# A change to a kernel

A Trainium2 kernel in Tile. Each change is traced through the code before it is run; then its result is given, and at the end why.

## The inputs

From the reference program:

~~~python
D_MODEL = 1024
BATCH = 1
SEQ = 2048
DEPTH = 1
MIX_WIDTH = D_MODEL
MLSTM_HEADS = 4
MLSTM_WIDTH = MIX_WIDTH // 2
MLSTM_V_DIM = MLSTM_WIDTH // MLSTM_HEADS
MLSTM_QK_DIM = MLSTM_V_DIM // 2
QK_WIDTH = MLSTM_HEADS * MLSTM_QK_DIM
QK_CONV = 4
CHUNK = 64
POOL_WIDTH = MIX_WIDTH - MLSTM_WIDTH
POOL_WINDOWS = (2, 4, 8, 16)
POOL_GROUPS = len(POOL_WINDOWS)
POOL_GROUP_DIM = POOL_WIDTH // POOL_GROUPS
D_FF = 2816
FFN_CONV = 3
EPS = 1e-6
SPLITS = (2 * QK_WIDTH,
          2 * QK_WIDTH + MLSTM_WIDTH,
          2 * QK_WIDTH + 2 * MLSTM_WIDTH,
          2 * QK_WIDTH + 2 * MLSTM_WIDTH + 2 * MLSTM_HEADS)
IN_WIDTH = SPLITS[-1] + POOL_WIDTH
kernel_name = "hymba_mlstm_multiscale_pool_convffn"
_drawn_inputs = setup_inputs
def setup_inputs(seed: int = 0) -> dict:
    key = jax.random.key(seed)
    ks = jax.random.split(key, 16)
    f32 = jnp.float32
    nrm = lambda k, shape, s: (jax.random.normal(k, shape, f32) * s).astype(f32)
    f_bias = jnp.broadcast_to(jnp.linspace(3.0, 6.0, MLSTM_HEADS, dtype=f32), (DEPTH, MLSTM_HEADS))
    b_gates = jnp.concatenate([nrm(ks[3], (DEPTH, MLSTM_HEADS), 0.1),
                               f_bias + nrm(ks[4], (DEPTH, MLSTM_HEADS), 0.1)], axis=-1)
    return {
        "x": nrm(ks[0], (BATCH, SEQ, D_MODEL), 1.0),
        "mix_norm": 1.0 + nrm(ks[1], (DEPTH, D_MODEL), 0.02),
        "w_in": nrm(ks[2], (DEPTH, D_MODEL, IN_WIDTH), D_MODEL ** -0.5),
        "b_gates": b_gates,
        "w_qk_conv": nrm(ks[5], (DEPTH, QK_CONV, 2 * QK_WIDTH), QK_CONV ** -0.5),
        "head_norm": 1.0 + nrm(ks[6], (DEPTH, MLSTM_WIDTH), 0.02),
        "w_pool": nrm(ks[7], (DEPTH, POOL_GROUPS, POOL_GROUP_DIM, POOL_GROUP_DIM), POOL_GROUP_DIM ** -0.5),
        "pool_scale": 1.0 + nrm(ks[8], (DEPTH, POOL_WIDTH), 0.02),
        "w_out": nrm(ks[9], (DEPTH, MIX_WIDTH, D_MODEL), MIX_WIDTH ** -0.5),
        "ffn_norm": 1.0 + nrm(ks[10], (DEPTH, D_MODEL), 0.02),
        "w_up": nrm(ks[11], (DEPTH, D_MODEL, 2 * D_FF), D_MODEL ** -0.5),
        "w_ffn_conv": nrm(ks[12], (DEPTH, FFN_CONV, 2 * D_FF), FFN_CONV ** -0.5),
        "b_ffn_conv": nrm(ks[13], (DEPTH, 2 * D_FF), 0.02),
        "w_down": nrm(ks[14], (DEPTH, D_FF, D_MODEL), D_FF ** -0.5),
        "final_norm": 1.0 + nrm(ks[15], (D_MODEL,), 0.02),
    }
def setup_inputs(seed=0):
    import zlib
    import numpy as np
    out = dict(_drawn_inputs(seed))
    spreads = {}
    factors = {'mix_norm': 3.136,
     'head_norm': 8.0,
     'pool_scale': 5.467,
     'ffn_norm': 4.608,
     'b_ffn_conv': 4.582,
     'final_norm': 2.864}
    for name, (base, spread) in spreads.items():
        noise = np.random.default_rng([zlib.crc32(name.encode()), seed]).standard_normal(out[name].shape)
        drawn = base * np.exp(spread * noise) if base else spread * noise
        out[name] = __import__('jax').numpy.asarray(drawn.astype(out[name].dtype))
    for name, factor in factors.items():
        out[name] = (out[name] * factor).astype(out[name].dtype)
    return out
~~~

## The kernel

This version passes the check below. Parts that the changes do not touch are left out, as marked.

~~~python
from contextlib import ExitStack
import concourse.bass as bass
import concourse.tile as tile
from concourse import mybir
F32 = mybir.dt.float32
F32R = mybir.dt.float32r
BF16 = mybir.dt.bfloat16
AF = mybir.ActivationFunctionType
ALU = mybir.AluOpType
AX = mybir.AxisListType
P = 128
SEQ = 2048
D = 1024
KT = D // P
BT = 512
NB = SEQ // BT
TT = BT // P
H = 4
# ... lines 19 to 21 left out
DFF = 2816
NJ = DFF // P
# ... lines 24 to 26 left out
HALO = 16
EPS = 1e-6
V_MIX = 0
V_FFN = V_MIX + KT
V_FIN = V_FFN + KT
# ... lines 32 to 37 left out
V_N = V_BG + TT * 8
# ... lines 39 to 46 left out
class Sides:
    def __init__(self):
        self.streams = []
    def add(self, steps, every=1):
        s = [steps, every, 0]
        self.streams.append(s)
        return s
    def tick(self):
        for s in list(self.streams):
            s[2] += 1
            if s[2] >= s[1]:
                s[2] = 0
                if next(s[0], self) is self:
                    self.streams.remove(s)
    def finish(self, *which):
        while any(s in self.streams for s in which or list(self.streams)):
# ... lines 63 to 65 left out
def trunk(tc, x, xT, w_in, w_gate, w_pool, w_out, w_up, w_down, vecs, cst, out):
    nc = tc.nc
    pe, act, dve, pool, sp = nc.tensor, nc.scalar, nc.vector, nc.gpsimd, nc.sync
    def f(ap):
        return ap.bitcast(F32)
    def split_h(h, src, scale=None):
        if scale is None:
            act.copy(out=h, in_=src)
        else:
            act.activation(h, src, AF.Copy, scale=scale)
    def split_l(h, l, src, scale=None):
        if scale is None:
            dve.tensor_tensor(out=l, in0=src, in1=f(h), op=ALU.subtract)
        else:
            dve.scalar_tensor_tensor(out=l, in0=src, scalar=scale, in1=f(h), op0=ALU.mult, op1=ALU.subtract)
    def split(h, l, src, scale=None):
        split_h(h, src, scale)
        split_l(h, l, src, scale)
    def products(o, terms, first=True, last=True, on=False):
        n = len(terms)
        for i, ((lh, ll), (rh, rl)) in enumerate(terms):
            pe.matmul(o, lhsT=lh, rhs=rh, start=first and i == 0, stop=False, skip_group_check=on)
            pe.matmul(o, lhsT=lh, rhs=rl, start=False, stop=False, skip_group_check=on)
            pe.matmul(o, lhsT=ll, rhs=rh, start=False, stop=last and i == n - 1, skip_group_check=on)
    def paired_products(outs, terms, first=True):
# ... lines 91 to 93 left out
    def parts(t, *idx):
        return t[(slice(None), 0) + idx], t[(slice(None), 1) + idx]
    sides = Sides()
    tick = sides.tick
    with ExitStack() as ctx:
        con = ctx.enter_context(tc.tile_pool(name="con", bufs=1, side="left"))
# ... lines 100 to 103 left out
        def big():
            return psum.tile([P, 512], F32, tag="big", name="big", bufs=4)
        def bank(shape):
            return psum.tile(shape, F32, tag="mm", name="mm", bufs=2)
        def nbank(shape):
            return psum.tile(shape, F32, tag="num", name="num", bufs=2)
        def exp_ln_tables():
            act.preload_act_table_set("natural_log_exp_and_others")
        def wait(n):
            for _ in range(n):
                yield
# ... lines 115 to 119 left out
        def spread_rsqrt(r, lhs, terms, lags=(2, 1, 0, 1), ring="mm", new=None):
            yield from wait(lags[0])
            slot = yield from take(ring, 2)
            v, y = [(new or bank)([P, BT])[:, 0:r.shape[-1]] for _ in range(2)]
            for i, t in enumerate(terms):
                pe.matmul(v, lhsT=lhs, rhs=t, start=i == 0, stop=i == len(terms) - 1)
            yield from wait(lags[1])
            dve.tensor_scalar(r, v, 1.0 / D, EPS, op0=ALU.mult, op1=ALU.add)
            yield from wait(lags[2])
            act.activation(y, v, AF.Ln, scale=1.0 / D, bias=eps)
            act.activation(y, y, AF.Exp, scale=-0.5)
            act.activation(v, y, AF.Square)
            yield from wait(lags[3])
            dve.scalar_tensor_tensor(out=r, in0=v, scalar=-0.5, in1=r, op0=ALU.mult, op1=ALU.mult)
            dve.scalar_tensor_tensor(out=r, in0=r, scalar=1.5, in1=y, op0=ALU.add, op1=ALU.mult)
            give(slot)
        def rsqrt(ssq, n, scale, tables=False):
# ... lines 137 to 148 left out
        vec = con.tile([P, V_N], F32, name="vec")
        ident = con.tile([P, P], F32, name="ident")
        ones = con.tile([P, 1], F32, name="ones")
        eps = con.tile([P, 1], F32, name="eps")
        ones_r = con.tile([P, P], F32R, name="ones_r")
# ... lines 154 to 158 left out
        sm1 = tc.alloc_tile_pool(name="sm1", bufs=2, side="right", reuse_waits="tile")
        ph1 = tc.alloc_tile_pool(name="ph1", bufs=1, side="right", reuse_waits="tile")
# ... lines 161 to 165 left out
        mix = tc.alloc_tile_pool(name="mix", bufs=1, side="left", reuse_waits="tile")
# ... lines 167 to 187 left out
        def project(op, evacuate, before=None, across=False):
# ... lines 189 to 209 left out
        flags = set()
        def until(*flag):
            while flag not in flags:
                yield
        def need(*flag):
            ticks = 0
            while flag not in flags:
                tick()
                ticks += 1
                assert ticks < 2000, flag
# ... lines 220 to 227 left out
        def take(ring, n=1):
            while (slots := reserve(ring, n)) is None:
                yield
            return slots
# ... lines 232 to 235 left out
        def give(slots, lag=0):
            def later():
                yield from wait(lag)
                given.update(slots)
            if lag:
                sides.add(later())
            else:
                given.update(slots)
# ... lines 244 to 246 left out
        def norm_scale(b):
            sq = sm1.tile([P, TT, 2], F32, tag="nsq", name="nsq")
# ... lines 249 to 255 left out
            if b == 0:
                for t in range(TT):
                    load(ph1.tile([P, 512], F32, tag=f"so{t}", name=f"so{t}"))
                yield from wait(2)
# ... lines 260 to 262 left out
                yield from wait(4)
# ... lines 264 to 268 left out
            else:
# ... lines 270 to 272 left out
                yield from wait(4)
                for n in range(2 * TT):
# ... lines 275 to 280 left out
                    yield from wait(2)
# ... lines 282 to 297 left out
            yield from wait(3)
            slot = yield from take("mm")
# ... lines 300 to 343 left out
        first = x_split(0, range(KT))
# ... lines 345 to 352 left out
        for _ in range(6):
# ... lines 354 to 370 left out
        def setup():
            slot = reserve("tmp", 1)
# ... lines 373 to 388 left out
            yield from wait(8)
# ... lines 390 to 395 left out
            yield from wait(16)
            slot = yield from take("tmp")
            wpr = tmp()[:, 0:512]
            sp.dma_start(wpr, w_pool)
            yield from wait(6)
# ... lines 401 to 412 left out
        state = {}
        def gates(b):
            slot = take_now("mm")
# ... lines 416 to 425 left out
        def conv(b):
            qk = state["qk", b]
            for i in range(4):
# ... lines 429 to 434 left out
                yield from wait(3)
# ... lines 436 to 439 left out
                yield from wait(2)
# ... lines 441 to 443 left out
        def in_phase(b):
            def qk_out(i, o):
# ... lines 446 to 448 left out
                if i == 0:
                    state["qk", b] = ph1.tile([P, 4, BT], F32, tag="qk", name="qk")
# ... lines 451 to 499 left out
        def chain(b):
            nonlocal m_now
            gl = state.pop(("gl", b))
            yield from wait(3)
            yield from until("r", b)
            slot = yield from take("mm")
# ... lines 506 to 523 left out
            yield from wait(4)
# ... lines 525 to 527 left out
            yield from wait(4)
            slot = yield from take("mm")
# ... lines 530 to 532 left out
            bs = sm1.tile([P, TT * H], F32, tag="bs", name="bs")
# ... lines 534 to 537 left out
            yield from wait(4)
            slot = yield from take("mm", 2)
# ... lines 540 to 548 left out
            yield from wait(2)
            slot = yield from take("mm")
# ... lines 551 to 559 left out
            yield from wait(2)
            slot = yield from take("mm")
# ... lines 562 to 579 left out
            yield from wait(2)
            slot = yield from take("mm")
# ... lines 582 to 604 left out
        def chunk(b, c, w):
# ... lines 606 to 633 left out
            yield from wait(3)
            slot = yield from take("mm")
# ... lines 636 to 645 left out
            yield from wait(3)
            slot = yield from take("mm", 2)
# ... lines 648 to 666 left out
            slot = yield from take("num", 2)
# ... lines 668 to 687 left out
        def heads(b):
            for c in range(TT):
                yield from until("pq", b, c)
                yield from until("o", b)
                slot = yield from take("num", 2)
# ... lines 693 to 719 left out
        def pool_sums(b):
            yield from until("u", b)
            yield from until("hs", b)
            for g, win in enumerate(WINDOWS):
                s, m, lo = u[g], 1, HALO - win + 1
                while m < win:
                    lo += m
                    slot = yield from take("tmp")
# ... lines 728 to 743 left out
                yield from wait(3)
                flags.add(("d", b, g))
        def pooling(b):
            if b < NB - 1:
                yield from until("op", b - 1)
            for g in range(4):
# ... lines 750 to 752 left out
                slot = yield from take("num")
# ... lines 754 to 761 left out
                yield from wait(2)
# ... lines 763 to 766 left out
        def heads_out(b):
            yield from until("hs", b)
            hs = [state.pop(("so", b, t)) for t in range(TT)]
            yield from wait(5)
            for h in range(H):
                slot = yield from take("mm")
# ... lines 773 to 778 left out
                yield from wait(2)
# ... lines 780 to 784 left out
        def scale2(b, r, ring):
            slot = yield from take(ring)
# ... lines 787 to 792 left out
        def out_proj(b, at=lambda hf: None):
# ... lines 794 to 799 left out
            def squares(k, o):
                act.activation(o, xr[k], AF.Square)
                yield from wait(2)
                if k == 0:
                    state["ss"] = mix.tile([P, BT], F32, tag="ss", name="ss")
                    dve.tensor_copy(state["ss"], o)
                else:
                    dve.tensor_tensor(out=state["ss"], in0=o, in1=state["ss"], op=ALU.add)
                if k == KT - 1:
                    flags.add(("ss", b))
                    if b < NB - 1:
                        sides.add(scale2(b, state["ss"], "prs"))
                    else:
                        act.dma_start(s2d, state["ss"])
            for hf in range(2):
                def load(k):
                    if k < KT:
                        xr[k] = mix.tile([P, BT], F32, tag="xr", name="xr", bufs=3)
                        sp.dma_start(xr[k], xT[b, k])
                def before(i):
                    if i == 0:
                        at(hf)
# ... lines 822 to 824 left out
                def evacuate(i, o):
# ... lines 826 to 828 left out
                    sides.add(squares(k, o))
                    load(k + 2)
                project(op, evacuate, before)
            flags.add(("op", b))
        flags.add(("op", -1))
        steps = setup()
        next(steps)
        sides.add(steps)
        scales = {0: sides.add(norm_scale(0))}
        for b in range(NB):
            in_phase(b)
            if b == 0:
                mixT += [per.tile([P, 2, BT], F32R, tag=f"mixT{k}", name=f"mixT{k}") for k in range(KT)]
            sides.add(pool_sums(b))
            sides.add(pooling(b))
            if b == 0:
                sides.add(heads_out(b))
            elif b < NB - 1:
                out_proj(b - 1)
                sides.add(heads_out(b))
            else:
                sides.add(heads_out(b))
                out_proj(b - 1)
        ff1 = ff2 = None
# ... lines 853 to 858 stand in the diff
        B_BASE, A_BASE = (0, 72), (28, 50, 100, 122)
        def op_slot(n):
            tag = SLOTS[n % NS]
            return (ff1 if tag[0] == "s" else per).tile([P, 2, 512], F32R, tag=tag, name="s")
        def w_slot(n):
            i = n % NW
            if i < NW1:
                return ff1.tile([P, 2, 512], F32R, tag=f"w{i}", name="w")
            if i < NW1 + 2:
                return per.tile([P, 2, 512], F32R, tag=f"hT{i}", name="w")
            return ff2.tile([P, 2, 512], F32R, tag="w8", name="w")
        up_order = [(0, p) for p in (A11, S1, S2, A12, S3)]
        for j in range(NJ):
            if j + 1 < NJ:
# ... lines 873 to 878 stand in the diff
            n = int(part[1])
            if part[0] == "u":
# ... lines 881 to 888 stand in the diff
        def raw_load(n):
            if n >= len(raw_units):
                return
            u = raw_units[n]
# ... lines 893 to 943 stand in the diff
            while n >= NS and n - NS not in s_used:
                yield
            if n < NS:
                if n >= KT + HOLD:
                    yield from until("op", NB - 1)
        def b_put(hh, p, kk, src):
            n = B_BASE[hh] + (7 * kk + p if hh else 4 * p + kk)
            yield from s_free(n)
            t = op_slot(n)
            split_h(t[:, 0], src)
            yield
            split_l(t[:, 0], t[:, 1], src)
            bs[hh, p, kk] = t
            flags.add(("b", hh, p, kk))
        def b_scale(x, k, r):
            act.activation(x, x, AF.Copy, scale=vec[:, V_FFN + k:V_FFN + k + 1])
            pool.tensor_tensor(out=x, in0=x, in1=r, op=ALU.mult)
        def sub(o, a, b, eng=dve):
            eng.tensor_tensor(out=o, in0=a, in1=b, op=ALU.subtract)
        XS = ((0, 0), (0, 1), (1, 1), (1, 0))
        def b_first():
            rr = [ff1.tile([P, 2, 512], F32, tag=f"w{NW1 - 1}", name="rr")]
            for a in range(2):
                sp.dma_start(rr[0][:, a], r2d[a])
            held = [ff1.tile([P, 2, 512], F32, tag=f"s{HOLD + i}", name="xh") for i in range(6)]
            x = {(i, 2 * n + c): held[2 * m + n][:, c] for m, i in enumerate((0, 1, 3)) for n in range(2) for c in range(2)}
            x.update({(2, kk): x_tile() for kk in range(4)})
            held.clear()
            def load(i):
                kh, a = XS[i]
                for kk in range(4):
                    k = kk + 4 * kh
                    sp.dma_start(x[i, kk], x2d[k // 2][a][:, k % 2])
            def scaled():
                for i, (kh, a) in enumerate(XS):
                    if i + 2 < 4:
                        load(i + 2)
# ... lines 981 to 986 stand in the diff
                        yield
            load(0)
# ... lines 989 to 1008 stand in the diff
                sp.dma_start(rs[a], r2d[2 * hh + a])
            loads = [(kk + 4 * kh, a) for kk in range(4) for kh, a in XS]
            xs = {}
            def load():
                if loads:
                    k, a = loads.pop(0)
                    xs[k, a] = x_tile()
                    sp.dma_start(xs[k, a], x2d[k // 2][2 * hh + a][:, k % 2])
            for _ in range(4):
                load()
            yield from wait(2)
            for kk in range(4):
                ks = [(kk + 4 * kh, a) for kh, a in XS]
                x = [xs.pop(i) for i in ks]
                b11, b12, b22, b21 = x
                for i, (k, a) in enumerate(ks):
                    b_scale(x[i], k, rs[a])
                    if i % 2:
                        yield
                yield from b_put(hh, A11, kk, b11)
                sub(b11, b12, b11)
                yield from b_put(hh, S1, kk, b11)
                sub(b11, b22, b11)
                sub(b12, b22, b12)
                yield from b_put(hh, S2, kk, b11)
                yield from b_put(hh, A12, kk, b21)
                sub(b21, b21, b11)
                yield from b_put(hh, S3, kk, b12)
                yield from b_put(hh, A22, kk, b21)
                yield from b_put(hh, S4, kk, b22)
                del x, b11, b12, b22, b21
                for _ in range(4):
                    load()
                yield
        def a_prep(b):
            hh, a = divmod(b, 2)
            xs = {}
            def load(j):
                if j < NJ:
                    yield from until("st", hh, j)
                    xs[j] = x_tile()
                    sp.dma_start(xs[j], act_d[hh][j][:, a])
            for j in range(4):
                yield from load(j)
            for j in range(NJ):
                n = A_BASE[b] + j
                yield from s_free(n)
                t = op_slot(n)
                x = xs.pop(j)
                split_h(t[:, 0], x)
                yield
                split_l(t[:, 0], t[:, 1], x)
                as_[b, j] = t
                del t, x
                flags.add(("a", b, j))
                yield from load(j + 4)
        def s_stream():
            yield from b_first()
            yield from a_prep(0)
            yield from a_prep(1)
            yield from b_prep(1)
            yield from a_prep(2)
            yield from a_prep(3)
        def at(hf):
            nonlocal ff1
            if hf == 0:
                need("pool", NB - 1)
                need("ho", NB - 1)
                ph1.release()
# ... lines 1078 to 1084 stand in the diff
        need("ss", NB - 1)
        mix.release()
        ff2 = tc.alloc_tile_pool(name="ff2", bufs=1, side="left", reuse_waits="tile")
        w_slot(NW1 + 2)
        halo = ff2.tile([P, 2 * NJ, 2], F32, name="halo")
        pool.memset(halo, 0.0)
        flags.add(("ff2",))
        def q_tile(i):
            return ff2.tile([P, 1032], F32, tag=f"q{i}", name="q")
        def last_scale():
            r = ff2.tile([P, BT], F32, tag="ss", name="r")
            sp.dma_start(r, s2d)
            yield from wait(100)
            yield from spread_rsqrt(r, f(ones_r), [r])
            act.dma_start(r2d[NB - 1], r)
        sides.add(last_scale())
# ... lines 1101 to 1106 stand in the diff
                tap = [vec[:, V_FC + 3 * ch + n:V_FC + 3 * ch + n + 1] for n in range(3)]
                act.activation(y[gv], pre[gv][:, 2:2 + HT], AF.Identity, scale=tap[2], bias=vec[:, V_FB + ch:V_FB + ch + 1])
                yield
                for n in (1, 0):
                    dve.scalar_tensor_tensor(out=y[gv], in0=pre[gv][:, n:n + HT], scalar=tap[n], in1=y[gv], op0=ALU.mult, op1=ALU.add)
                    if n:
                        yield
# ... lines 1114 to 1122 stand in the diff
            flags.add(("st", hh, j))
        def up_half(hh):
            n0 = first_item[f"u{hh}"]
            A, C, r, pre = {}, {}, {}, {}
            def pre_tile(gv, j):
                t = pre[j, gv] = q_tile(2 * gv + j % 2)
                pool.tensor_copy(t[:, 0:2], halo[:, gv * NJ + j])
                return t
            def after(j, p, o):
                def copied(i):
                    t = r[j, i] = ff2.tile([P, 512], F32, tag=f"r{i}", name="r")
                    act.copy(out=t, in_=o)
                if p == A11:
                    copied(0)
                elif p == A12:
                    if j > 1:
                        yield from until("act", hh, j - 2)
                    t = pre_tile(0, j)
                    dve.tensor_tensor(out=t[:, 2:2 + 512], in0=o, in1=r.pop((j, 0)), op=ALU.add)
                elif p == S2:
                    copied(1)
                elif p == S3:
                    copied(2)
                    if j > 1:
                        yield from until("act", hh, j - 2)
                    t = pre_tile(1, j)
                    dve.tensor_tensor(out=t[:, 2 + 512:2 + HT], in0=C[j], in1=r.pop((j, 2)), op=ALU.add)
                elif p == A22:
                    act.copy(out=pre[j, 1][:, 2:2 + 512], in_=o)
                elif p == S4:
                    dve.tensor_tensor(out=pre[j, 0][:, 2 + 512:2 + HT], in0=o, in1=r.pop((j, 1)), op=ALU.add)
                    sides.add(activate(hh, j, [pre.pop((j, gv)) for gv in range(2)]))
                flags.add(("after", hh, j, p))
                yield
            for i, (j, p) in enumerate(up_order):
                n = n0 + i
                need("w", n)
                for kk in range(4):
                    need("b", hh, p, kk)
                if p in (S2, S3, A22):
                    need("after", hh, j, {S2: A11, S3: S2, A22: S3}[p])
                if p == S4:
                    need("after", hh, j, S3)
                if p == A11:
                    o = A[j] = big()
                elif p == S1:
                    o = C[j] = big()
                elif p == A12:
                    o = nbank([P, 512])
                else:
                    o = C.pop(j) if p == S4 else A.pop(j) if p == A22 else A[j]
                w = ws.pop(n)
                for m in range(2):
                    terms = [(parts(w, slice(kk * P, kk * P + P)), parts(bs[hh, p, kk])) for kk in (2 * m, 2 * m + 1)]
                    products(o, terms, first=m == 0 and p in (A11, S1, A12), last=m == 1, on=p not in (A11, S1, A12))
                    del terms
                    if m == 1:
                        del w
                        w_used.add(n)
                        if j == NJ - 1:
                            for kk in range(4):
                                del bs[hh, p, kk]
                                s_used.add(B_BASE[hh] + (7 * kk + p if hh else 4 * p + kk))
                        if p != S1:
                            sides.add(after(j, p, o))
                        del o
                    tick()
        down_banks = []
        def down(b):
            hh, a = divmod(b, 2)
            n = first_item[f"d{b}"]
            acc = []
            def acc_load():
                yield from until("st", hh, NJ - 1)
                for i in range(4):
                    t = q_tile(4 * (b % 2) + i)[:, 0:2 * BT].rearrange("p (i c) -> p i c", i=2)
                    sp.dma_start(t, x2d[i][b])
                    acc.append(t)
# ... lines 1201 to 1206 stand in the diff
                    down_banks.append(0)
                for j in range(NJ):
                    need("w", n)
                    need("a", b, j)
                    w, s = ws.pop(n), as_[b, j]
                    for i in range(4):
                        products(o[i], [(parts(w, slice(i * P, (i + 1) * P)), parts(s))], first=j == 0, last=j == NJ - 1)
                        if j == NJ - 1:
                            need("acc", b)
                            k = 4 * h + i
                            x = acc[k // 2][:, k % 2]
                            dve.tensor_tensor(out=x, in0=o[i], in1=x, op=ALU.add)
                            sides.add(squares2(b, acc, k, x))
                            o[i] = None
                        if i == 3:
                            del w, s
                            w_used.add(n)
                            n += 1
                            if h:
                                del as_[b, j]
# ... lines 1227 to 1232 stand in the diff
                    yield from until("summed", b - 1)
                state["ss"] = ff2.tile([P, BT], F32, tag="ss", name="ss")
                act.activation(state["ss"], x, AF.Square)
            else:
                yield from until("sq", b, k - 1)
                ss = state["ss"]
                slot = yield from take("mm")
                o = bank([P, BT])
                act.activation(o, x, AF.Square)
                yield
                dve.tensor_tensor(out=ss, in0=o, in1=ss, op=ALU.add)
# ... lines 1244 to 1268 stand in the diff
        up_half(0)
        down(0)
        down(1)
        up_half(1)
        down(2)
        down(3)
        sides.finish()
        ff1.tile([P, 24], F32, name="pad2")
        ff2.release()
        ff1.release()
        per.release()
def kernel(**inputs):
    import numpy as np
    import concourse.bacc as bacc
    from concourse.bass_utils import run_bass_kernel_spmd
    def arr(name):
        return np.asarray(inputs[name], dtype=np.float32)
    def cols(v):
# ... lines 1287 to 1291 left out
    vecs = np.concatenate([
        cols(arr("mix_norm")[0]), cols(arr("ffn_norm")[0]), cols(arr("final_norm")), cols(arr("head_norm")[0]), cols(arr("pool_scale")[0]),
        taps.reshape(4, 4, P).transpose(2, 1, 0).reshape(P, 16),
        ftaps.reshape(3, 2 * NJ, P).transpose(2, 1, 0).reshape(P, 2 * NJ * 3),
# ... lines 1296 to 1301 left out
    for g, win in enumerate(WINDOWS):
        cst[:, C_TAB + g * HALO:C_TAB + (g + 1) * HALO] = win / np.minimum(np.arange(1, HALO + 1), win)
    arrays = {
        "x": arr("x")[0],
        "xT": arr("x")[0].reshape(NB, BT, KT, P).transpose(0, 2, 3, 1),
        "w_in": groups.reshape(KT // 2, 2, P, 4, 512).transpose(3, 0, 2, 1, 4),
        "w_gate": w[:, 1536:1544].reshape(KT, P, 8).transpose(1, 0, 2),
        "w_pool": arr("w_pool")[0].transpose(1, 0, 2).reshape(P, 512),
        "w_out": arr("w_out")[0].reshape(KT // 2, 2, P, 2, 512).transpose(3, 0, 2, 1, 4),
        "w_up": arr("w_up")[0].reshape(KT, P, 2, NJ, P).transpose(3, 2, 1, 0, 4),
        "w_down": arr("w_down")[0],
# ... lines 1313 to 1315 left out
    arrays = {n: np.ascontiguousarray(a) for n, a in arrays.items()}
    nc = bacc.Bacc("TRN2", target_bir_lowering=False, num_devices=1, dynamic_dma_scratch_size=1024)
    args = [nc.dram_tensor(f"in_{n}", a.shape, F32, kind="ExternalInput").ap() for n, a in arrays.items()]
# ... lines 1319 to 1323 left out
~~~

## The check

Each version is built for the chip and then run in the instruction-level simulator with its race detector on. The run must end, and the outputs must be finite and agree with the reference within bounds. A version can fail by a data race, a semaphore race, a deadlock, NaN or inf, wrong values, a read of memory that it has not written, or a refusal by the build. The simulator fills memory that was never written with NaN and refuses most reads of bytes that still belong to an earlier tile. Tile gives a tile its slot at its first write; tiles of one tag take their slots in the order in which the code first writes them, while other ready work may be reordered; a deadlock over slots is found when the kernel is built.

## Change 1, to the kernel above

~~~diff
--- before.py
+++ after.py
@@ -853,6 +853,7 @@
         PRODUCTS = ("11", "S1", "S2", "12", "S3", "22", "S4")
         A11, S1, S2, A12, S3, A22, S4 = range(7)
         NS, NS1, NW, NW1, NX = 28, 14, 9, 6, 5
+        GROUPS = ((0, 4), (4, 8), (8, 12), (12, 16), (16, 20), (20, 22))
         HOLD = NS1 - 6
         SLOTS = [f"mixT{i}" for i in range(KT)] + [f"s{i}" for i in range(HOLD)] + [f"hT{i}" for i in range(6)] \
             + [f"s{HOLD + i}" for i in (2, 3, 0, 1, 4, 5)]
@@ -873,6 +874,8 @@
                 up_order += [(j + 1, A11), (j, A22), (j + 1, S1), (j, S4), (j + 1, S2), (j + 1, A12), (j + 1, S3)]
             else:
                 up_order += [(j, A22), (j, S4)]
+        tail = [(NJ - 2, A22), (NJ - 2, S4), (NJ - 1, S2), (NJ - 1, S1), (NJ - 1, S3), (NJ - 1, A12), (NJ - 1, A22), (NJ - 1, S4)]
+        up_order[-len(tail):] = tail
         items, raw_units, first_item = [], [], {}
         for part in ("u0", "d0", "d1", "u1", "d2", "d3"):
             first_item[part] = len(items)
@@ -881,8 +884,11 @@
                 items += [("u", n, j, p) for j, p in up_order]
                 raw_units += [("u", n, j) for j in range(NJ)]
             else:
-                items += [("d", n, h, j) for h in range(2) for j in range(NJ)]
-                raw_units += [("d", n, h, i) for h in range(2) for i in range(0, NJ, 4)]
+                halves = range(2 if n < NB - 1 else 1)
+                items += [("d", n, h, j) for h in halves for j in range(NJ)]
+                raw_units += [("d", n, h, i) for h in halves for i in range(0, NJ, 4)]
+        items += [("e", NB - 1, k, g) for k in range(KT // 2, KT) for g in range(len(GROUPS))]
+        raw_units += [("e", NB - 1, k, i) for k in range(KT // 2, KT) for i in range(2)]
         raw_tiles, ws, bs, as_ = {}, {}, {}, {}
         w_used, s_used = set(), set()
         raw_at = {u: n for n, u in enumerate(raw_units)}
@@ -893,51 +899,81 @@
             t = raw_tiles[u] = ff1.tile([P, 2, KT, P], F32, tag=f"raw{n % 2}", name="raw")
             if u[0] == "u":
                 sp.dma_start(t, w_up[u[2]].rearrange("g p k c -> p g k c"))
+            elif u[0] == "e":
+                k, i = u[2:]
+                lo, hi = ((0, 12), (12, NJ))[i]
+                src = w_down[lo * P:hi * P, k * P:(k + 1) * P].rearrange("(j p) c -> p j c", p=P)
+                sp.dma_start(t.rearrange("p g k c -> p (g k) c")[:, 0:hi - lo], src)
             else:
                 h, lo = u[2:]
                 hi = min(lo + 4, NJ)
                 src = w_down[lo * P:hi * P, h * 512:(h + 1) * 512].rearrange("(j p) c -> p j c", p=P)
                 sp.dma_start(t.rearrange("p g k c -> p (g k c)")[:, 0:(hi - lo) * 512].rearrange("p (j c) -> p j c", c=512), src)
         def w_source(it, raw):
+            if it[0] == "e":
+                lo, hi = GROUPS[it[3]]
+                at = (lo - 12 * (it[3] // 3)) * P
+                return raw.rearrange("p g k c -> p (g k c)")[:, at:at + (hi - lo) * P]
             if it[0] == "d":
                 at = it[3] % 4 * 512
                 return raw.rearrange("p g k c -> p (g k c)")[:, at:at + 512]
             p = it[3]
             q = [[raw[:, g, 4 * h:4 * h + 4].rearrange("p k c -> p (k c)") for h in range(2)] for g in range(2)]
-            if p == S1:
-                src = state["s1"] = ff1.tile([P, 512], F32, tag="sum", name="sum")
-                dve.tensor_tensor(out=src, in0=q[1][0], in1=q[1][1], op=ALU.add)
-                return src
-            if p == S2:
+            if p in (S1, S2):
+                src = state.pop("s1", None)
+                if src is None:
+                    src = state["s1"] = ff1.tile([P, 512], F32, tag="sum", name="sum")
+                    dve.tensor_tensor(out=src, in0=q[1][0], in1=q[1][1], op=ALU.add)
+                if p == S1:
+                    return src
                 dve.tensor_tensor(out=q[1][0], in0=q[0][0], in1=q[1][0], op=ALU.subtract)
-                dve.tensor_tensor(out=q[0][0], in0=state.pop("s1"), in1=q[0][0], op=ALU.subtract)
+                dve.tensor_tensor(out=q[0][0], in0=src, in1=q[0][0], op=ALU.subtract)
             elif p == S4:
                 dve.tensor_tensor(out=q[0][1], in0=q[0][1], in1=q[0][0], op=ALU.subtract)
             return {A11: q[0][0], S2: q[0][0], A12: q[0][1], S3: q[1][0], A22: q[1][1], S4: q[0][1]}[p]
         def w_stream():
-            for n, it in enumerate(items):
-                while n >= NW and n - NW not in w_used:
-                    yield
-                if n == NW1 - 1:
-                    yield from until("rr")
-                elif NW1 <= n < NW1 + 2:
-                    yield from until("op", NB - 1)
-                elif n == NW1 + 2:
-                    yield from until("ff2")
-                u = ("u", *it[1:3]) if it[0] == "u" else ("d", *it[1:3], it[3] // 4 * 4)
-                while u not in raw_tiles:
-                    yield
-                src = w_source(it, raw_tiles[u])
-                w = w_slot(n)
-                split_h(w[:, 0], src)
-                yield
-                split_l(w[:, 0], w[:, 1], src)
+            def done(n, it, w, src):
+                m = src.shape[-1]
+                split_l(w[:, 0, 0:m], w[:, 1, 0:m], src)
                 ws[n] = w
-                del w, src
                 flags.add(("w", n))
-                if it[3] == S4 if it[0] == "u" else it[3] % 4 == 3 or it[3] == NJ - 1:
+                if it[3] == S4 if it[0] == "u" else it[3] % 3 == 2 if it[0] == "e" else it[3] % 4 == 3 or it[3] == NJ - 1:
+                    u = unit_of(it)
                     del raw_tiles[u]
                     raw_load(raw_at[u] + 2)
+            def unit_of(it):
+                if it[0] == "e":
+                    return ("e", *it[1:3], it[3] // 3)
+                return ("u", *it[1:3]) if it[0] == "u" else ("d", *it[1:3], it[3] // 4 * 4)
+            summed = rounded = None
+            for n in range(len(items) + 2):
+                if rounded:
+                    done(*rounded)
+                    rounded = None
+                if summed:
+                    k, it, src = summed
+                    summed = None
+                    while k >= NW and k - NW not in w_used:
+                        yield
+                    if k == NW1 - 1:
+                        yield from until("rr")
+                    elif NW1 <= k < NW1 + 2:
+                        yield from until("op", NB - 1)
+                    elif k == NW1 + 2:
+                        yield from until("ff2")
+                    w = w_slot(k)
+                    split_h(w[:, 0, 0:src.shape[-1]], src)
+                    rounded = k, it, w, src
+                    del w, src
+                if n < len(items):
+                    u = unit_of(items[n])
+                    while u not in raw_tiles:
+                        if rounded:
+                            done(*rounded)
+                            rounded = None
+                        yield
+                    summed = n, items[n], w_source(items[n], raw_tiles[u])
+                yield
         def x_tile():
             return ff1.tile([P, 512], F32, tag="x", name="x", bufs=NX)
         def s_free(n):
@@ -981,6 +1017,8 @@
                     for kk in range(4):
                         b_scale(x[i, kk], kk + 4 * kh, rr[0][:, a])
                         flags.add(("x2", i, kk))
+                        if (i, kk) == (1, 3):
+                            raw_load(1)
                         if (i, kk) == (3, 3):
                             rr.clear()
                             flags.add(("rr",))
@@ -989,20 +1027,38 @@
             load(1)
             yield from wait(2)
             sides.add(scaled())
-            for p in range(7):
-                for kk in range(4):
-                    if p < 4:
-                        yield from until("x2", p, kk)
-                    if p == S1:
-                        sub(x[0, kk], x[1, kk], x[0, kk])
-                    elif p == S2:
-                        sub(x[1, kk], x[2, kk], x[1, kk], pool)
-                        sub(x[0, kk], x[2, kk], x[0, kk])
-                    elif p == A22 and kk == 0:
-                        for i in range(4):
-                            sub(x[3, i], x[3, i], x.pop((0, i)))
-                    i = {A11: 0, S1: 0, S2: 0, A12: 3, S3: 1, A22: 3, S4: 2}[p]
-                    yield from b_put(0, p, kk, x.pop((i, kk)) if p > A12 else x[i, kk])
+            yield from wait(5)
+            last = None
+            def low(last):
+                n, src, t = last
+                split_l(t[:, 0], t[:, 1], src)
+                bs[0, n // 4, n % 4] = t
+                flags.add(("b", 0, n // 4, n % 4))
+            for n in range(28):
+                p, kk = divmod(n, 4)
+                if p < 4:
+                    yield from until("x2", p, kk)
+                if p == S1:
+                    sub(x[0, kk], x[1, kk], x[0, kk])
+                elif p == S2:
+                    sub(x[1, kk], x[2, kk], x[1, kk], pool)
+                    sub(x[0, kk], x[2, kk], x[0, kk])
+                elif p == A22:
+                    sub(x[3, kk], x[3, kk], x.pop((0, kk)))
+                i = {A11: 0, S1: 0, S2: 0, A12: 3, S3: 1, A22: 3, S4: 2}[p]
+                src = x.pop((i, kk)) if p > A12 else x[i, kk]
+                if last and n >= KT + HOLD:
+                    low(last)
+                    last = None
+                yield from s_free(n)
+                t = op_slot(n)
+                split_h(t[:, 0], src)
+                if last:
+                    low(last)
+                last = n, src, t
+                del src, t
+                yield
+            low(last)
         def b_prep(hh):
             rs = [ff2.tile([P, 512], F32, tag=f"r{1 + a}", name="rr") for a in range(2)]
             for a in range(2):
@@ -1078,7 +1134,6 @@
                 sm1.release()
                 ff1 = tc.alloc_tile_pool(name="ff1", bufs=1, side="right", reuse_waits="tile")
                 raw_load(0)
-                raw_load(1)
                 sides.add(s_stream())
                 sides.add(w_stream())
         out_proj(NB - 1, at)
@@ -1101,6 +1156,7 @@
         def activate(hh, j, pre):
             if hh and j < 2:
                 yield from until("fin", 1)
+            yield
             y = [q_tile(4 + 2 * gv + j % 2)[:, 0:HT] for gv in range(2)]
             for gv in range(2):
                 ch = gv * NJ + j
@@ -1114,9 +1170,10 @@
                 if hh == 0:
                     pool.tensor_copy(halo[:, ch], pre[gv][:, HT:HT + 2])
                 yield
-                if gv == 0:
+                if gv == 1:
                     act.activation(y[0], y[0], AF.Silu)
             flags.add(("act", hh, j))
+            yield
             dve.tensor_tensor(out=y[0], in0=y[0], in1=y[1], op=ALU.mult)
             yield from wait(2)
             sp.dma_start(act_d[hh][j], y[0].rearrange("p (a c) -> p a c", a=2))
@@ -1201,6 +1258,9 @@
                 flags.add(("acc", b))
             sides.add(acc_load())
             for h in range(2):
+                if (b, h) == (NB - 1, 1):
+                    down_last(acc, n)
+                    break
                 o = []
                 for _ in range(4):
                     o.append(nbank([P, BT]) if len(down_banks) % 6 in (2, 3) else big())
@@ -1227,6 +1287,79 @@
                                 s_used.add(A_BASE[b] + j)
                         if i % 2:
                             tick()
+        def down_last(acc, n):
+            b = NB - 1
+            exp_ln_tables()
+            for k in range(KT // 2, KT - 1):
+                o = big()
+                for lo, hi in GROUPS:
+                    need("w", n)
+                    w = ws.pop(n)
+                    for j in range(lo, hi):
+                        products(o, [(parts(w, slice((j - lo) * P, (j - lo + 1) * P)), parts(as_[b, j]))], first=j == 0, last=j == NJ - 1)
+                        if j + 1 == hi:
+                            del w
+                            w_used.add(n)
+                            n += 1
+                        if j % 2:
+                            tick()
+                x = acc[k // 2][:, k % 2]
+                dve.tensor_tensor(out=x, in0=o, in1=x, op=ALU.add)
+                del o
+                sides.add(squares2(b, acc, k, x))
+            for k in (1, 3, 5):
+                x = acc[k // 2][:, k % 2]
+                need("sq", b, k)
+                act.activation(x, x, AF.Copy, scale=vec[:, V_FIN + k:V_FIN + k + 1])
+            k = KT - 1
+            r = ff2.tile([P, BT], F32, tag="rn", name="rn")
+            sq = ff2.tile([P, BT], F32, tag="r0", name="sq")
+            for c in range(2):
+                cs = slice(c * BT // 2, (c + 1) * BT // 2)
+                o = big()[:, 0:BT // 2]
+                for g, (lo, hi) in enumerate(GROUPS):
+                    need("w", n + g)
+                    w = ws[n + g]
+                    for j in range(lo, hi):
+                        s = as_[b, j]
+                        products(o, [(parts(w, slice((j - lo) * P, (j - lo + 1) * P)), (s[:, 0, cs], s[:, 1, cs]))], first=j == 0, last=j == NJ - 1)
+                        if j % 2:
+                            tick()
+                need("sq", b, k - 1)
+                x = acc[k // 2][:, k % 2]
+                dve.tensor_tensor(out=x[:, cs], in0=o, in1=x[:, cs], op=ALU.add)
+                del o
+                sides.add(final_part(acc, r, sq, cs, c))
+        def final_part(acc, r, sq, cs, c):
+            k = KT - 1
+            slot = yield from take("mm", 2)
+            v, y = [bank([P, BT])[:, 0:BT // 2] for _ in range(2)]
+            r, sq, x = r[:, cs], sq[:, cs], acc[k // 2][:, k % 2, cs]
+            act.activation(sq, x, AF.Square)
+            if c == 0:
+                yield from wait(3)
+            pe.matmul(v, lhsT=f(ones_r), rhs=state["ss"][:, cs], start=True, stop=False)
+            pe.matmul(v, lhsT=f(ones_r), rhs=sq, start=False, stop=True)
+            dve.tensor_scalar(r, v, 1.0 / D, EPS, op0=ALU.mult, op1=ALU.add)
+            act.activation(y, v, AF.Ln, scale=1.0 / D, bias=eps)
+            act.activation(y, y, AF.Exp, scale=-0.5)
+            act.activation(v, y, AF.Square)
+            if c == 0:
+                yield from wait(2)
+            dve.scalar_tensor_tensor(out=r, in0=v, scalar=-0.5, in1=r, op0=ALU.mult, op1=ALU.mult)
+            dve.scalar_tensor_tensor(out=r, in0=r, scalar=1.5, in1=y, op0=ALU.add, op1=ALU.mult)
+            give(slot)
+            for k in range(KT):
+                x = acc[k // 2][:, k % 2, cs]
+                if k in (1, 3, 5):
+                    pool.tensor_tensor(out=x, in0=x, in1=r, op=ALU.mult)
+                else:
+                    dve.scalar_tensor_tensor(out=x, in0=x, scalar=vec[:, V_FIN + k:V_FIN + k + 1], in1=r, op0=ALU.mult, op1=ALU.mult)
+                if k % 2:
+                    at = (NB - 1) * BT
+                    sp.dma_start(out[k // 2][:, :, at + cs.start:at + cs.stop], acc[k // 2][:, :, cs])
+                    if c == 0:
+                        yield
         def squares2(b, acc, k, x):
             if k == 0:
                 if b:
@@ -1244,25 +1377,21 @@
                 give(slot)
             flags.add(("sq", b, k))
             if k == KT - 1:
+                assert b < NB - 1
                 sides.add(final(b, acc))
         def final(b, acc):
-            last = b == NB - 1
             exp_ln_tables()
             if b:
                 yield from until("fin", b - 1)
             r = ff2.tile([P, BT], F32, tag="rn", name="rn")
-            yield from spread_rsqrt(r, f(ones_r), [state.pop("ss")], (0, 1, 0, 1) if last else (8, 2, 0, 1))
+            yield from spread_rsqrt(r, f(ones_r), [state.pop("ss")], (8, 2, 0, 1))
             flags.add(("summed", b))
             for k in range(KT):
                 x, g = acc[k // 2][:, k % 2], vec[:, V_FIN + k:V_FIN + k + 1]
-                if last and k in (1, 3, 5):
-                    act.activation(x, x, AF.Copy, scale=g)
-                    pool.tensor_tensor(out=x, in0=x, in1=r, op=ALU.mult)
-                else:
-                    dve.scalar_tensor_tensor(out=x, in0=x, scalar=g, in1=r, op0=ALU.mult, op1=ALU.mult)
+                dve.scalar_tensor_tensor(out=x, in0=x, scalar=g, in1=r, op0=ALU.mult, op1=ALU.mult)
                 if k % 2:
                     sp.dma_start(out[k // 2][:, :, b * BT:(b + 1) * BT], acc[k // 2])
-                if not last and k % 2:
+                if k % 2:
                     yield
                 yield
             flags.add(("fin", b))
~~~

### Trace

**Step 1. Hunks in order.**
- `GROUPS` is added: six row groups of `w_down`.
- `tail` replaces the last 8 entries of `up_order`.
- The second half of `d3` becomes "e" items, 4 columns × 6 groups, with two raw units per column.
- `raw_load` and `w_source` gain an "e" branch. `w_source` may now meet S2 before S1.
- `w_stream` becomes a three-stage pipeline: source, `split_h`, then `done`.
- `raw_load(1)` moves into `scaled`.
- `b_first` delays each `split_l` by one step.
- `activate` gains yields and moves Silu later.
- `down_last` and `final_part` are new (tags `rn`, `r0`, `big`, `mm`). `final` loses its `last` path.

**Step 2. Does `tail` hold the same items?**
The old last 8 are (20,A22),(21,S1),(20,S4),(21,S2),(21,A12),(21,S3),(21,A22),(21,S4). The new list is a permutation of them.

S2 accumulates into `A[21]`, opened by A11. S1 opens `C[21]` before S3, whose `after` reads `C[j]`. A12 now follows S3, so could `after(S4)` index `pre[21,0]` before `after(A12)` made it? A22 executes `need("after", hh, 21, S3)`, and `after(S3)` waits for the same flag, `act` 19. `after(A12)` sits right behind it in the stream list, so it passes in the same tick at the latest. S4 comes later still.

For `r1`, (20,S4) pops before (21,S2) writes. Live `big` tiles peak at A20, C20, A21, C21, which is four.

**Step 3. In-place edits of raw under the pipeline.**
Trip n does `done(n-2)`, then `split_h(n-1)`, then `w_source(n)`. The low half of n-1 is therefore taken after `w_source(n)`. Can that call overwrite the source of n-1?
- Start: A11(0), S1(1), S2(2). S2 overwrites `q[0][0]` on trip 2, and `done(0)` opens that trip. The source of S1 is the `sum` tile, which S2 only reads.
- Middle: S4(j) precedes S2(j+1), a different raw. S1(j+1) precedes S4(j), also a different one.
- Last: S2(21) makes `sum` and leaves it in `state`. S1 pops it and returns it, and S1 writes no raw. A12 then A22 then S4: S4 rewrites `q[0][1]`, the source of A12, but `done(A12)` comes first on that trip.

The algebra holds: S2 is `sum - q[0][0]` in both orders, and `q[1][0]` becomes S3's value before S3.

**Step 4. Can `w_stream` stall on itself?**
Slot k waits for `k - NW` in `w_used`. Every item up to k-1 was finished by `done` at the head of that trip, so the consumer can proceed. While a raw unit is missing, `if rounded: done(*rounded)` runs first, so the item in hand is finished before the stream waits. The two extra trips, `range(len(items) + 2)`, flush the last item.

In `done`, `raw_load(raw_at[u] + 2)` runs while `src` and the tuple `rounded` still name the old raw, whereas the former code had `del w, src` first. Does that close a slot cycle? If release follows Python references, it comes right after `done` returns, with no instruction traced between except the new DMA. The release depends on accessors that are all already traced, up to `split_l`, and none of them depends on the new load. A cycle would need the release to be held behind that DMA, which nothing printed shows. This stays a small risk.

**Step 5. "e" items.**
Unit 0 holds 12×128 = 1536 columns and unit 1 holds 10×128 = 1280, both within 2048. Group 2 starts at 1024, group 3 at 0, and group 5 at 1024 with width 256. `it[3] % 3 == 2` retires the unit after groups 2 and 5.

Group 5 fills only `w[:, :, 0:256]`. `down_last` reads j = 20, 21 at columns 0:256, all written. After h = 0, `n` is `first_item["d3"] + 22`, the first "e" item. Column 7 keeps six of the nine w slots. Its last item waits for the slot of column 6, group 2, already marked used.

**Step 6. `raw_load(1)` and `b_first`.**
Unit 1 is first wanted at item 5, and `while u not in raw_tiles` waits for it with ticks. Slot 5 waits for `rr`, set at (3,3), which is after the load at (1,3).

In `b_first`, `low(last)` for n-1 follows the subtractions of n. At n=4, `x[0,0]` changes while the pending source is `x[0,3]`. At n=8 it is again `x[0,3]`. At n=20, `x[3,0]` changes while the pending one is the popped `x[1,3]`. None coincide.

Slots s8 to s13 still hold x until popped. n=24 takes s8, whose `x[0,0]` and `x[0,1]` go at n=20 and 21. n=25 takes s9, whose last use is at n=23. n=26 and 27 take s12 and s13, holding `x[3,0..3]`, whose last low half is issued by `low(last)` at the start of n=24. For n ≥ 16, `last = None` drops the references before `op_slot`.

**Step 7. `activate`.**
The flag `act` still follows all reads of `pre`. The generator holds `pre` about three ticks longer, until the store. The next user of that tag is normally some nine items, 18 ticks, after S4(j), against about ten ticks of `activate`. With hh=1 and j=0, `until("fin", 1)` can eat that slack, so the new `pre` may be written while the old name lives. As in step 4, the old tile's accessors do not depend on the new one. `y` for j+2 comes after the store of j.

**Step 8. `down_last` and `final_part`.**
`state["ss"]` sums k = 0..6, because `need("sq", b, k - 1)` precedes each half. The seventh square is added by the second matmul, so v is the full sum. `sq` and `r` are written by column half before being read. Columns 1, 3 and 5 are scaled only after their `sq` flag, then multiplied by `r`. The other columns get both factors in one VectorE instruction. GpSimd touches only `x` and `r`, both SBUF, which respects the Trainium skill's PSUM page (GpSimd cannot access PSUM).

`give(slot)` for c=0 precedes yields while `v, y` live. Does c=1 take the two `mm` banks too early? c=0 ends on about its tenth tick, and the second half's loop ticks 11 times before c=1 is added. Even a closer meeting leaves every use of v and y before the `give`.

`rn` was last used by `final(2)`, which needs under 30 ticks after its start. `down(3)` has 44 in its first half alone. `exp_ln_tables()` precedes the Ln and Exp, and the last Silu was issued before `st` 21. The Square and Copy activations between them were already used beside those tables.

**Step 9. End of run.**
`as_`, `ws` and `state["ss"]` keep tiles at `ff2.release()`. The passing program also holds `halo` there, and the mix tile in `state["ss"]` at `mix.release()`, so live names at a release are accepted. `squares2` asserts `b < NB - 1` only at k = 7, which `down_last` never passes for b = 3.

**Step 10. Weighing.**
No wrong index, unwritten read or certain cycle was found. The riskiest new access is the in-place S2/S4 editing of raw beside delayed low halves, closed by `done(*rounded)` at the head of each trip. The remaining danger is a slot deadlock from references held across `raw_load`, which would be met at build. The forecast is that the version passes.

Verdict before the run: it passes the check (chance of passing: 72 in 100).

### Result

The version passed the check. It also gave the right result on a Trainium2 chip.

## Why change 1 passed

A near version deadlocked:

~~~text
DeadlockException: Deadlock detected!
Tile r_9747 (needed by I-9748, InstTensorCopy from kernel.py::1173) is waiting for a slot of tag 'r1' of pool 'ff2' (bufs=1); all of that tag's slots are held by r_9594.
Tile x_9787 (needed by I-9788, InstDMACopy from kernel.py::1088) is waiting for a slot of tag 'x' (without tag= or offset=, a tile's tag is its name) of pool 'ff1' (bufs=5); all of that tag's slots are held by x_9716, x_9729, x_9741, x_9757, x_9771.
If the tiles on a line above must be live at the same time, raise bufs= for their tag or give some of them another tag.
  line 1359, in kernel: with tile.TileContext(nc) as tc:
~~~

From that version to this one (the hunks that bear on the fault; 10 others are left out):

~~~diff
--- before.py
+++ after.py
@@ -874,5 +875,5 @@
             else:
                 up_order += [(j, A22), (j, S4)]
-        tail = [(NJ - 2, A22), (NJ - 1, S1), (NJ - 1, S2), (NJ - 1, A12), (NJ - 1, S3), (NJ - 2, S4), (NJ - 1, A22), (NJ - 1, S4)]
+        tail = [(NJ - 2, A22), (NJ - 2, S4), (NJ - 1, S2), (NJ - 1, S1), (NJ - 1, S3), (NJ - 1, A12), (NJ - 1, A22), (NJ - 1, S4)]
         up_order[-len(tail):] = tail
         items, raw_units, first_item = [], [], {}
~~~

The place most easily broken was tag `r1`, which has one slot (`bufs=1` for `ff2`). `copied(1)` for (j+1, S2) needs a new `r` there, while the old one lives until the add after (j, S4) pops `r.pop((j, 1))`. The passing `tail` puts `(NJ - 2, S4)` before `(NJ - 1, S2)`, so the pop is written before the new copy.

The near version put `(NJ - 1, S2)` third and `(NJ - 2, S4)` sixth. Its message names a new `r_9747` waiting for `r1`, held by `r_9594`; likely these are `r[21, 1]` and `r[20, 1]`. The old slot is freed only by the add after (20, S4). In that order (21, S3) comes before (20, S4), and it accumulates into `A[21]`, which the stuck copy must read first. The kernel runs under `tc.manual_schedule()`, where each engine issues its instructions in the order in which the kernel wrote them, so (20, S4) cannot run and the cycle closes.

The second wait, five `x` tiles held, is likely a consequence of the same stall. The rule, that a tag with `bufs=1` has one slot, held here until the old tile's last reader, comes from the message and the code. Tile found the deadlock while building, so that version gives no program.

The trace in hindsight. The forecast was right. Step 2 decided it: "(20,S4) pops before (21,S2) writes" is exactly the pair the near version reversed. One false count there: "peak at A20, C20, A21, C21, which is four". In the printed `tail`, A22 and S4 of 20 pop their tiles, and (21,S2) follows, before (21,S1) opens `C[21]`; A20, C20 and A21 are three, and `C[21]` never meets A20. By the same count the loop also peaks at three, since (j, A22) pops `A[j]` before (j+1, S1) opens `C[j+1]`; the four `big` slots suffice. Steps 4 and 7 left slot release across held references to a guess about the builder; the pass settles that it does not deadlock here. Step 8 miscounts too: "The seventh square" added by the second matmul is the eighth, that of k = 7, since k = 0..6 are already seven. The other recounted numbers hold.

To carry over. When a change reorders products that share single-slot tags, check for each tag that the old tile's last reader is written before the new tile's first write, and that no in-order engine queue holds that reader behind the new writer.
